# A change to a kernel

A Trainium2 kernel in Tile. Each change is traced through the code before it is run; then its result is given, and at the end why.

## The inputs

From the reference program:

~~~python
D_MODEL = 2048
BATCH = 1
SEQ = 128
DEPTH = 1
DEC_BATCH = 1
DEC_SEQ = 512
PAST_LEN = 128
GRID_W = 64
N_HEADS = 8
QK_NOPE_DIM = 128
ROPE_DIM = 64
V_DIM = 128
KV_RANK = 256
ATTN_W = N_HEADS * V_DIM
CONV_W = D_MODEL - ATTN_W
CONV_K = 3
Q_COLS = N_HEADS * (QK_NOPE_DIM + ROPE_DIM)
IN_COLS = Q_COLS + KV_RANK + ROPE_DIM + 3 * CONV_W
D_FF = -(-8 * D_MODEL // (3 * 256)) * 256
Q_BLOCK = 128
ROPE_THETA = 10000.0
EPS = 1e-6
kernel_name = "hybrid_mla_shortconv_diffusion_step"
_drawn_inputs = setup_inputs
def setup_inputs(seed: int = 0) -> dict:
    key = jax.random.key(seed)
    ks = jax.random.split(key, 24)
    f32 = jnp.float32
    def nrm(k, shape, s=1.0):
        return jax.random.normal(k, shape, f32) * s
    def gain(k, shape):
        return 1.0 + 0.05 * jax.random.normal(k, shape, f32)
    return {
        'x_prompt': nrm(ks[0], (BATCH, SEQ, D_MODEL)),
        'x_sample': nrm(ks[1], (DEC_BATCH, DEC_SEQ, D_MODEL)),
        'cache_ckv': nrm(ks[2], (DEC_BATCH, DEPTH, PAST_LEN, KV_RANK)),
        'cache_krope': nrm(ks[3], (DEC_BATCH, DEPTH, PAST_LEN, ROPE_DIM)),
        'c': nrm(ks[4], (DEC_BATCH, D_MODEL)),
        'c_ctx': nrm(ks[5], (D_MODEL,)),
        'w_ada': nrm(ks[6], (DEPTH, D_MODEL, 6 * D_MODEL), 0.5 * D_MODEL ** -0.5),
        'b_ada': nrm(ks[7], (DEPTH, 6 * D_MODEL), 0.02),
        'g_norm1': gain(ks[8], (DEPTH, D_MODEL)),
        'w_in': nrm(ks[9], (DEPTH, D_MODEL, IN_COLS), D_MODEL ** -0.5),
        'g_kv': gain(ks[10], (DEPTH, KV_RANK)),
        'w_uk': nrm(ks[11], (DEPTH, KV_RANK, N_HEADS, QK_NOPE_DIM), KV_RANK ** -0.5),
        'w_uv': nrm(ks[12], (DEPTH, KV_RANK, N_HEADS, V_DIM), KV_RANK ** -0.5),
        'w_conv': nrm(ks[13], (DEPTH, CONV_K, CONV_W), CONV_K ** -0.5),
        'g_attn_out': gain(ks[14], (DEPTH, ATTN_W)),
        'g_conv_out': gain(ks[15], (DEPTH, CONV_W)),
        'w_out': nrm(ks[16], (DEPTH, D_MODEL, D_MODEL), D_MODEL ** -0.5),
        'g_norm2': gain(ks[17], (DEPTH, D_MODEL)),
        'w_gate_up': nrm(ks[18], (DEPTH, D_MODEL, 2 * D_FF), D_MODEL ** -0.5),
        'w_down': nrm(ks[19], (DEPTH, D_FF, D_MODEL), D_FF ** -0.5),
        'g_final': gain(ks[20], (D_MODEL,)),
    }
def setup_inputs(seed=0):
    import zlib
    import numpy as np
    out = dict(_drawn_inputs(seed))
    spreads = {}
    factors = {'cache_krope': 3.351, 'g_attn_out': 5.654, 'g_conv_out': 5.62, 'g_norm2': 4.099}
    for name, (base, spread) in spreads.items():
        noise = np.random.default_rng([zlib.crc32(name.encode()), seed]).standard_normal(out[name].shape)
        drawn = base * np.exp(spread * noise) if base else spread * noise
        out[name] = __import__('jax').numpy.asarray(drawn.astype(out[name].dtype))
    for name, factor in factors.items():
        out[name] = (out[name] * factor).astype(out[name].dtype)
    return out
~~~

## The kernel

This version passes the check below. Parts that the changes do not touch are left out, as marked.

~~~python
from contextlib import ExitStack
import numpy as np
import concourse.bacc as bacc
import concourse.bass as bass
import concourse.tile as tile
from concourse import mybir
from concourse.bass_utils import run_bass_kernel_spmd
F32 = mybir.dt.float32
F32R = mybir.dt.float32r
AF = mybir.ActivationFunctionType
ALU = mybir.AluOpType
AX = mybir.AxisListType
P = 128
D = 2048
KT = D // P
NH = 8
NOPE = 128
ROPE = 64
KVR = 256
CW = 1024
DFF = 5632
NMID = DFF // P
CHUNK = 4
NU = KT // 4
ND_U = (NMID - CHUNK) // 4
WINDOW = KT // 2
S = 512
C = 128
QK = NOPE + ROPE
SCALE = QK ** -0.5
EPS = 1e-6
GRID_W = 64
NR, NT, ND = 57, 3, 6
NEARLY = 8
GROUPS = [(0,), (1,)] + [(k, k + 1) for k in range(2, KT, 2)]
RATES = (1.3, 0.0, 1.3, 0.0, 0.2)
PRODUCTS = (("p1", 0, "b11", 322), ("p2", 1, "b21", 322), ("p6", 5, "t2", 322), ("p7", 3, "t3", 322),
            ("p4", 2, "t4", 322), ("p5", 4, "n1", 320), ("p3", 6, "b22", 320))
LAG = 1
_OFF = {}
def _columns(*names):
    n = 0
    for name, w in names:
        _OFF[name] = (n, n + w)
        n += w
    return n
NFIRST = _columns(("bada1", 2 * 32), ("g1", 2 * KT), ("gkv", 2), ("ctx", 2 * P), ("ctxkr", P), ("sel", 4))
NCONST = _columns(("bada2", 2 * 64), ("g2", 2 * KT), ("gattn", 8), ("gconv", 8), ("gfin", KT), ("wconv", 24), ("ident", P))
def build(nc, a):
    with tile.TileContext(nc, schedule_with_timeline_sim=True) as tc, ExitStack() as es:
        pool = es.enter_context(tc.tile_pool(name="sb", bufs=1))
        dram = es.enter_context(tc.tile_pool(name="dr", bufs=1, space=bass.MemoryType.DRAM))
        _emit(nc, tc, pool, dram, a)
def _emit(nc, tc, pool, dram, a):
    V, A, T, G = nc.vector, nc.scalar, nc.tensor, nc.gpsimd
    psums = ExitStack()
    psum = psums.enter_context(tc.tile_pool(name="ps", bufs=1, space=bass.MemoryType.PSUM, reuse_waits="tile"))
    def R(dtype=F32, shape=(P, 2, 320), name="r"):
        return pool.tile(list(shape), dtype, name=name, tag="R", bufs=NR)
    def T1(dtype=F32, shape=(P, 2, 320), name="t1"):
        return pool.tile(list(shape), dtype, name=name, tag="T1", bufs=NT)
    def T2(dtype=F32, shape=(P, 2, 320), name="t2"):
        return pool.tile(list(shape), dtype, name=name, tag="T2", bufs=NT)
    def brief(n, name):
        return pool.tile([P, n], F32, name=name, tag="D", bufs=ND)
    def dr(name, shape):
        return dram.tile(list(shape), F32, name=name, tag=name, bufs=1)
    def tagged(tag, shape, bufs, dtype=F32):
        return pool.tile(list(shape), dtype, name=tag, tag=tag, bufs=bufs)
    def small(shape, name, bufs=2):
        return tagged(name, shape, bufs)
    def psA():
        return psum.tile([P, 2, 512], F32, name="psA", tag="psA", bufs=2)
    def psB():
        return psum.tile([P, 512], F32, name="psB", tag="psB", bufs=4)
    def sam(t):
        return t[:, :, 0:256]
    def pro(t):
        return t[:, :, 256:320]
    def row(t):
        return t[:, :, 0:320]
    def two(ap, n):
        return ap.rearrange("p (j n) -> p j n", j=2)
    PARTS = ((0, sam), (1, pro))
    def last_of(engine):
        return next(i for i in reversed(nc.cur_bb.bb.instructions) if i.engine == engine.engine)
    class after:
        def __init__(self, *ins):
            self.c = [tc.issue_after(i) for i in ins]
        def __enter__(self):
            for c in self.c:
                c.__enter__()
        def __exit__(self, *e):
            for c in self.c:
                c.__exit__(*e)
    def split(hi, lo, src):
        A.copy(hi, src)
        return V.tensor_tensor(lo, src, hi.bitcast(F32), op=ALU.subtract)
    def split_mul(hi, lo, src, s):
        A.mul(hi, src, s)
        V.scalar_tensor_tensor(lo, src, s, hi.bitcast(F32), op0=ALU.mult, op1=ALU.subtract)
    def load(src, shape):
        raw = tagged("wr", shape, 2)
        nc.sync.dma_start(raw, src)
        return raw
    def wsplit(raw):
        hi, lo = tagged("wh", raw.shape, 2, F32R), tagged("wl", raw.shape, 2, F32R)
        newest[V] = split(hi, lo, raw).ins
        background(2)
        return hi, lo
    def mm3(out, w, x, first, last, n=320, halves=(0, 1)):
        for i, (p, q) in enumerate(((0, 0), (0, 1), (1, 0))):
            for j in halves:
                newest[T] = T.matmul(out[:, j, 0:n], w[p], x[q][:, j, 0:n], start=first and i == 0, stop=last and i == 2).ins
    def fetch(dst, src):
        with after(newest[nc.sync]):
            newest[nc.sync] = nc.sync.dma_start(dst, src).ins
    newest = {}
    cc = pool.tile([P, KT, 2], F32, name="cc")
    newest[nc.sync] = nc.sync.dma_start(cc, a["cc"]).ins
    const = pool.tile([P, NCONST], F32, name="const")
    const1 = R(F32, (P, NFIRST))
    def cst(name, *dims):
        lo, hi = _OFF[name]
        ap = (const1 if name in ("bada1", "g1", "gkv", "ctx", "ctxkr", "sel") else const)[:, lo:hi]
        if len(dims) == 2:
            ap = ap.rearrange("p (a b) -> p a b", a=dims[0])
        return ap
    ident = cst("ident")
    bada = cst("bada2", 64, 2)
    ones = pool.tile([P, P], F32, name="ones")
    G.memset(ones, 1.0)
    eps = pool.tile([P, 1], F32, name="eps")
    G.memset(eps, EPS)
    sc = pool.tile([P, KT, 2], F32, name="sc")
    scp = R(F32, (P, KT, 32))
    G.memset(scp, 0.0)
    A.activation(sc, cc, AF.Silu)
    A.copy(scp[:, :, 0:2], sc)
    mod1 = pool.tile([P, KT, 2, 2], F32, name="mod1")
    mod2 = pool.tile([P, 64, 2], F32, name="mod2")
    def rstd(ssq, width, halves=(0, 1), out=None, wide=False):
        out = out or R()
        v, t = T2(), T1()
        pa = psA() if wide else None
        ps = {j: pa[:, j, 0:320] if wide else psB()[:, 0:320] for j in halves}
        for j in halves:
            T.matmul(ps[j], ones, ssq[:, j, :], start=True, stop=True)
        for j in halves:
            A.activation(t[:, j, :], ps[j], AF.Ln, bias=eps, scale=1.0 / width)
            V.tensor_scalar(v[:, j, :], ps[j], 1.0 / width, EPS, op0=ALU.mult, op1=ALU.add)
        hs = slice(halves[0], halves[-1] + 1)
        vv, tt, oo = v[:, hs, :], t[:, hs, :], out[:, hs, :]
        A.activation(oo, tt, AF.Exp, scale=-0.5)
        V.tensor_tensor(tt, oo, oo, op=ALU.mult)
        V.scalar_tensor_tensor(tt, tt, -0.5, vv, op0=ALU.mult, op1=ALU.mult)
        V.scalar_tensor_tensor(oo, tt, 1.5, oo, op0=ALU.add, op1=ALU.mult)
        return out
    def add_sq(acc, t, first, e=G):
        if first:
            A.activation(acc, t, AF.Square)
        else:
            q = T2()
            qv = q if len(t.shape) == 3 else q[:, 0, :]
            A.activation(qv, t, AF.Square)
            e.tensor_tensor(acc, acc, qv, op=ALU.add)
    def ada1(g):
        pb = psB()
        for q in range(4):
            if q % 2:
                ws = [R(F32, (P, 2, 256)) for _ in range(2)]
                for i in range(2):
                    fetch(ws[i], a["ada1"][g, q, :, 2 * i:2 * i + 2])
            else:
                w = tagged("wr", (P, 4, 256), 2)
                fetch(w, a["ada1"][g, q])
                ws = [w[:, 0:2], w[:, 2:4]]
            for i in range(2):
                for j in range(4):
                    T.matmul(pb[32 * j:32 * j + 32, 0:P], scp[:, 4 * q + 2 * i + j // 2, :],
                             ws[i][:, j // 2, (j % 2) * P:(j % 2 + 1) * P], start=q + i == 0, stop=q + i == 4)
        if g == 0:
            fetch(const1, a["const1"])
        ev = small([P, 256], "ev", 1)
        A.copy(ev[:, 0:P], pb[:, 0:P])
        T.matmul(pb[:, 256:260], ev[:, 0:P], cst("sel"), start=True, stop=True)
        b = cst("bada1").rearrange("p (s k v) -> p k s v", s=2, v=2)[:, g]
        V.tensor_tensor(mod1[:, g], two(pb[:, 256:260], 2), b, op=ALU.add)
        V.scalar_tensor_tensor(mod1[:, g, 1], mod1[:, g, 1], 1.0, cst("g1", KT, 2)[:, g, :], op0=ALU.add, op1=ALU.mult)
    def ada2(b):
        acc = [brief(512, "acc") for _ in range(2)]
        for q in range(8):
            ws = [brief(512, "aw") for _ in range(2)]
            for kk in range(2):
                nc.sync.dma_start(ws[kk], a["ada2"][b, q, :, kk])
            for kk in range(2):
                k = 2 * q + kk
                with after(newest[V]):
                    for v in range(2):
                        if k == 0:
                            V.tensor_scalar(acc[v], ws[kk], sc[:, k, v:v + 1], None, op0=ALU.mult)
                        else:
                            V.scalar_tensor_tensor(acc[v], ws[kk], sc[:, k, v:v + 1], acc[v],
                                                   op0=ALU.mult, op1=ALU.add)
                yield
        yield
        yield
        with after(newest[T]):
            pb = psB()
            for v in range(2):
                for j in range(4):
                    T.matmul(pb[32 * j:32 * j + 32, v * P:(v + 1) * P], ones[:, 0:32], acc[v][:, j * P:(j + 1) * P],
                             start=True, stop=True)
            ev = small([P, 256], "ev", 1)
            A.copy(ev, pb[:, 0:256])
        yield
        with after(newest[T]):
            for v in range(2):
                T.transpose(pb[:, 256 + v * P:256 + (v + 1) * P], ev[:, v * P:(v + 1) * P], ident)
            col = pb[:, 256:512].rearrange("p (v j x) -> p j v x", v=2, j=4)[:, :, :, 0]
            fs = slice(4 * b, 4 * b + 4)
            V.tensor_tensor(mod2[:, fs, :], col, bada[:, 4 * b:4 * b + 4, :], op=ALU.add)
            if 8 <= b < 12:
                g = cst("g2", KT, 2)[:, 4 * (b - 8):4 * (b - 8) + 4, :]
                V.scalar_tensor_tensor(mod2[:, fs, :], mod2[:, fs, :], 1.0, g, op0=ALU.add, op1=ALU.mult)
    def ada2_steps():
        prev = iter(())
        for b in (0, 1, 2, 3, 4, 8, 5, 9, 6, 10, 7, 11, 12, 13, 14, 15):
            gen = ada2(b)
            for _ in range(16):
                next(gen)
                next(prev, None)
                yield b
            prev = gen
        for _ in prev:
            yield b
    steps = ada2_steps()
    credit = [0.0, 0.0]
    def background(n):
        credit[0] += n * credit[1]
        while credit[0] >= 1:
            credit[0] -= 1
            next(steps, None)
    def rest_of_background():
        for _ in steps:
            pass
    def modulate(xk, sh, sc_):
        hi, lo = R(F32R, (P, 2, 322)), R(F32R, (P, 2, 322))
        for v, f in PARTS:
            split_mul(f(hi), f(lo), f(xk), sc_[:, v:v + 1])
        split(hi[:, :, 320:322], lo[:, :, 320:322], sh.unsqueeze(2).broadcast_to([P, 2, 2]))
        return hi, lo
    def scaled(ps, r, out=None):
        t, c2 = out or T1(), small([P, 2], "c2", 3)
        V.tensor_tensor(t, row(ps), r, op=ALU.mult)
        V.tensor_copy(c2, ps[:, :, 320])
        return t, c2
    def finish(ps, r, out=None):
        t, c2 = scaled(ps, r)
        o = R() if out is None else None
        for v, f in PARTS:
            A.activation(f(o) if out is None else out[v], f(t), AF.Identity, bias=c2[:, v:v + 1])
        return o
    hs = []
    part = [None] * NEARLY
    ssq = R()
    for k in GROUPS[0]:
        ada1(k)
    for gi, ks in enumerate(GROUPS):
        ws = {}
        for k in ks:
            x = T1()
            fetch(x, a["x"][k])
            raw = [R(F32, (P, 4, P)) for _ in range(2)]
            for i in range(2):
                fetch(raw[i], a["w_early"][k][:, 4 * i:4 * i + 4])
            hs.append(modulate(x, mod1[:, k, 0], mod1[:, k, 1]))
            add_sq(ssq, x, k == 0)
            ws[k] = [tagged(n, (P, NEARLY, P), 2, F32R) for n in ("wh", "wl")]
            for i in range(2):
                newest[V] = split(*(t[:, 4 * i:4 * i + 4, :] for t in ws[k]), raw[i]).ins
        if gi + 1 < len(GROUPS):
            for k in GROUPS[gi + 1]:
                ada1(k)
        for m in range(NEARLY):
            ps = psA()
            for k in ks:
                mm3(ps, [t[:, m, :] for t in ws[k]], hs[k], k == ks[0], k == ks[-1], 322)
            if gi == 0:
                part[m] = R(F32, (P, 2, 322))
                V.tensor_copy(part[m], ps[:, :, 0:322])
            else:
                V.tensor_tensor(part[m], ps[:, :, 0:322], part[m], op=ALU.add)
    r1 = rstd(ssq, D)
    nc.sync.dma_start(const, a["const"])
    cos, sin = R(F32, (P, 2, 256)), R(F32, (P, 2, 256))
    nc.sync.dma_start(cos, a["rope"][0])
    nc.sync.dma_start(sin, a["rope"][1])
    def rope(p):
        o, t = R(), T2(F32, (P, 2, 256))
        V.tensor_tensor(sam(o), sam(p), cos, op=ALU.mult)
        for q in range(4):
            i, o_ = 32 * q, 32 * (q ^ 1)
            V.tensor_tensor(t[o_:o_ + 32], sam(p)[i:i + 32], sin[i:i + 32], op=ALU.mult)
        V.tensor_tensor(sam(o), sam(o), t, op=ALU.add)
        A.copy(pro(o), pro(p))
        return o
    ckv_h, ckv_l = [R(F32R, (P, 640)) for _ in range(2)], [R(F32R, (P, 640)) for _ in range(2)]
# ... lines 309 to 313 left out
    def early_ckv():
        ps = [finish(part[i], r1) for i in range(2)]
        q = R()
        add_sq(q, ps[0], True)
        add_sq(q, ps[1], False, V)
        rk = rstd(q, KVR)
        ctx = cst("ctx", 2, P)
        for i in range(2):
            n = T1()
            V.scalar_tensor_tensor(n, ps[i], cst("gkv")[:, i:i + 1], rk, op0=ALU.mult, op1=ALU.mult)
            split(ckv_h[i][:, 0:128], ckv_l[i][:, 0:128], ctx[:, i, :])
            split(two(ckv_h[i][:, 128:640], 256), two(ckv_l[i][:, 128:640], 256), sam(n))
            A.copy(two(ckvp[:, i, :], 64), pro(n))
        nc.scalar.dma_start(a["o_ckv"], ckvp)
    def early_kr():
        ko = rope(finish(part[2], r1))
        split(kr_h[:, 0:128], kr_l[:, 0:128], cst("ctxkr"))
        split(two(kr_h[:, 128:640], 256), two(kr_l[:, 128:640], 256), sam(ko))
        for i in range(2):
            G.memset(krp[i], 0.0)
            A.copy(two(krp[i][64 * i:64 * i + 64, :], 64), pro(ko)[64 * i:64 * i + 64])
        nc.scalar.dma_start(a["o_kr"], krp[0][0:64, :])
    def early_qr():
        qr.append(rope(finish(part[3 + len(qr)], r1)))
    def early_qn():
        qn.append(finish(part[7], r1))
    early = [early_ckv, early_kr, early_qr, early_qr, early_qr, early_qr, early_qn]
    def proj(w, xs, pieces=(0, 1), n=320):
        ps = psA()
        lo, hi = 8 * pieces[0], 8 * pieces[-1] + 8
        raw = load(w[:, lo:hi], (P, hi - lo, P))
        for k in range(hi - lo):
            if k % 8 == 0:
                ws = wsplit(raw[:, k:k + 8, :])
            mm3(ps, [t[:, k % 8, :] for t in ws], xs[k], k == 0, k == hi - lo - 1, n)
        return ps
    def seq(t):
        return two(t[:, 0:S], 256), two(t[:, S:640], 64)
    credit[1] = RATES[0]
    wcv = cst("wconv", 8, 3)
    conv = [dr(f"conv{c}", (P, 640)) for c in range(8)]
    cssq = R()
    for c in range(8):
        z, y = T2(F32, (P, 640)), T2(F32, (P, 640))
        finish(proj(a["w_rest"][3 * c], hs, n=322), r1, seq(z))
        t, c2 = scaled(proj(a["w_rest"][3 * c + 1], hs, n=322), r1)
        for v, f in PARTS:
            V.scalar_tensor_tensor(seq(z)[v], f(t), c2[:, v:v + 1], seq(z)[v], op0=ALU.add, op1=ALU.mult)
        A.mul(y, z, wcv[:, c, 1:2])
        for lo, hi in ((0, S), (S, 640)):
            V.scalar_tensor_tensor(y[:, lo + 1:hi], z[:, lo:hi - 1], wcv[:, c, 0:1], y[:, lo + 1:hi],
                                   op0=ALU.mult, op1=ALU.add)
            V.scalar_tensor_tensor(y[:, lo:hi - 1], z[:, lo + 1:hi], wcv[:, c, 2:3], y[:, lo:hi - 1],
                                   op0=ALU.mult, op1=ALU.add)
        t, c2 = scaled(proj(a["w_rest"][3 * c + 2], hs, n=322), r1, R())
        for v, f in PARTS:
            V.scalar_tensor_tensor(f(t), f(t), c2[:, v:v + 1], seq(y)[v], op0=ALU.add, op1=ALU.mult)
        nc.scalar.dma_start(two(conv[c], 320), t)
        if early:
            early.pop(0)()
# ... lines 374 to 378 left out
    def kv_pair(pr):
        raw = load(a["w_kv"][pr], (P, 2, 2, 256))
        both = wsplit(raw)
        uk, uv = [t[:, 0] for t in both], [t[:, 1] for t in both]
        pk = R(F32, (P, 5, C))
        def keys(e):
            cs = slice(e * P, (e + 1) * P)
            ps = psA()
            for r in range(2):
                mm3(ps, [t[:, r, cs] for t in uk], (two(ckv_h[r], 320), two(ckv_l[r], 320)), r == 0, r == 1)
            kh, kl = R(F32R), R(F32R)
            split(kh, kl, row(ps))
# ... lines 391 to 418 left out
    def q_split(h):
        pr, e = h // 2, h % 2
        qh, ql, qs = R(F32R, (P, S)), R(F32R, (P, S)), R(F32R, (P, S))
        split_mul(two(qh, 256), two(ql, 256), sam(qn[h]), SCALE)
        a0, b0 = 64 * e, 64 * (1 - e)
        split_mul(two(qs[a0:a0 + 64, :], 256), two(qs[b0:b0 + 64, :], 256), sam(qr[pr])[a0:a0 + 64], SCALE)
        qp = small([P, C], "qnp")
        A.mul(two(qp, 64), pro(qn[h]), SCALE)
        return qh, ql, qs, qp
    anchor = []
    def softmax(s, p):
        nm, sm = small([P, 1], "nm", 3), small([P, 1], "sm", 3)
        i = V.tensor_reduce(nm, s, axis=AX.XY if len(s.shape) == 3 else AX.X, op=ALU.max, negate=True)
        anchor[:] = [A.activation(p, s, AF.Exp, bias=nm, accum_out=sm).ins, i.ins]
        V.reciprocal(sm, sm)
        V.tensor_scalar(p, p, sm, None, op0=ALU.mult)
# ... lines 435 to 484 left out
    def gain(t, g):
        hl = R(F32R), R(F32R)
        split_mul(*hl, t, g)
        return hl
# ... lines 489 to 511 left out
    def add_gated(ps, r, m):
        t = T1()
        V.tensor_tensor(t, row(ps), r, op=ALU.mult)
        for v, f in PARTS:
            V.scalar_tensor_tensor(f(x1[m]), f(t), mod2[:, m, v:v + 1], f(x1[m]), op0=ALU.mult, op1=ALU.add)
# ... lines 517 to 519 left out
    with after(*late):
# ... lines 521 to 525 left out
        for m in range(KT):
# ... lines 527 to 533 left out
            if m == 12:
                with after(newest[T]):
                    ra = rstd(assq, CW, out=assq)
    del nv
    def splits(xs, n, wide):
        (b1, b2), e = xs, G if wide else V
        ta, tb = T1(F32, (P, 2, n)), T2(F32, (P, 2, n))
        e.tensor_tensor(ta[:, 0], b1[:, 1], b2[:, 1], op=ALU.subtract)
        e.tensor_tensor(ta[:, 1], b1[:, 1], b1[:, 0], op=ALU.subtract)
        e.tensor_tensor(tb[:, 0], b2[:, 1], ta[:, 1], op=ALU.subtract)
        e.tensor_tensor(tb[:, 1], b2[:, 0], tb[:, 0], op=ALU.subtract)
        out = {}
        one = R(F32R, (P, 2, n))
        split(one[:, 0], one[:, 1], b1[:, 0])
        out["b11"] = one[:, 0], one[:, 1]
        for t, names in ((b2, ("b21", "b22")), (ta, ("t3", "n1")), (tb, ("t2", "t4"))):
            hi, lo = R(F32R, (P, 2, n)), R(F32R, (P, 2, n))
            split(hi, lo, t)
            for k, name in enumerate(names):
                out[name] = hi[:, k], lo[:, k]
        return out
    ssq = R()
# ... lines 556 to 558 left out
    for m in range(KT):
        add_gated(proj(a["w_out"][m], na, (1,)), ra, m)
        add_sq(ssq, x1[m], m == 0, G if m < KT - 2 else V)
        u = (T1 if m % 2 else T2)(F32, (P, 2, 322))
        for v, f in PARTS:
            A.mul(f(u), f(x1[m]), mod2[:, 32 + m, v:v + 1])
        G.tensor_copy(u[:, 0, 320:322], mod2[:, 16 + m, :])
        G.memset(u[:, 1, 320:322], 0.0)
        nc.scalar.dma_start(two(x1d[m], 320), x1[m])
        us.append(u)
        if m % 2:
            hs.append(splits(us, 322, False))
            us = []
    del na, x1
    r2 = rstd(ssq, D, wide=True)
    psums.close()
    psum = psums.enter_context(tc.tile_pool(name="ps8", bufs=1, space=bass.MemoryType.PSUM, reuse_waits="tile"))
    def psB():
        return psum.tile([P, 512], F32, name="bank", tag="bank", bufs=8)
    def weights(src):
        q = tagged("wr", (P, 2, 8, P), 2)
        nc.sync.dma_start(q[:, :, 0:4, :], src)
        V.tensor_tensor(q[:, :, 4:6, :], q[:, :, 1:4:2, :], q[:, :, 0:1, :].broadcast_to([P, 2, 2, P]), op=ALU.add)
        V.tensor_tensor(q[:, :, 6, :], q[:, :, 5, :], q[:, :, 1, :], op=ALU.add)
        V.tensor_tensor(q[:, :, 7, :], q[:, :, 6, :], q[:, :, 2, :], op=ALU.add)
        hi, lo = tagged("wh", (P, 2, 7, P), 2, F32R), tagged("wl", (P, 2, 7, P), 2, F32R)
        newest[V] = split(hi, lo, q[:, :, 1:8, :]).ins
        background(2)
        return hi, lo
    def seven(units):
        ps = {}
        for u, (src, xs) in enumerate(units):
            w = weights(src)
            for name, i, x, n in PRODUCTS:
                if u == 0:
                    ps[name] = psB()
                n = min(n, xs[0][x][0].shape[-1])
                for kp in range(2):
                    for t, (p, q) in enumerate(((0, 0), (0, 1), (1, 0))):
                        newest[T] = T.matmul(ps[name][:, 0:n], w[p][:, kp, i, :], xs[kp][x][q][:, 0:n],
                                             start=u + kp + t == 0, stop=u == len(units) - 1 and kp + t == 3).ins
        return ps
    mid = [dr(f"mid{i}", (P, 640)) for i in range(NMID)]
    credit[1] = RATES[4]
    for i in range(NMID):
        ps = seven([(a["w_gu"][i, u], hs[2 * u:2 * u + 2]) for u in range(NU)])
        e0, e1 = T1(F32, (P, 2, 322)), T2(F32, (P, 2, 322))
        g, up = T1(F32, (P, 2, 322)), T2(F32, (P, 2, 322))
        t, u2, u3, u4 = e0[:, 0], e0[:, 1], e1[:, 0], e1[:, 1, 0:320]
        A.copy(t, ps["p1"][:, 0:322])
        V.tensor_tensor(g[:, 0], ps["p2"][:, 0:322], t, op=ALU.add)
        V.tensor_tensor(u2, t, ps["p6"][:, 0:322], op=ALU.subtract)
        V.tensor_tensor(u3, u2, ps["p7"][:, 0:322], op=ALU.subtract)
        V.tensor_tensor(up[:, 0], ps["p4"][:, 0:322], u3, op=ALU.subtract)
        V.tensor_tensor(u4, u2[:, 0:320], ps["p5"][:, 0:320], op=ALU.subtract)
        V.tensor_tensor(up[:, 1, 0:320], ps["p5"][:, 0:320], u3[:, 0:320], op=ALU.subtract)
        V.tensor_tensor(g[:, 1, 0:320], ps["p3"][:, 0:320], u4, op=ALU.add)
        G.tensor_tensor(row(g), row(g), r2, op=ALU.mult)
        G.tensor_tensor(row(up), row(up), r2, op=ALU.mult)
        for v, f in PARTS:
            A.activation(f(g), f(g), AF.Silu, bias=g[:, 0, 320 + v:321 + v])
            V.scalar_tensor_tensor(f(up), f(up), up[:, 0, 320 + v:321 + v], f(g), op0=ALU.add, op1=ALU.mult)
        nc.scalar.dma_start(two(mid[i], 320), row(up))
    del hs, r2
    rest_of_background()
    y = [[dr(f"y{mp}_{i}", (P, 640)) for i in range(2)] for mp in range(KT // 2)]
    there = {}
    visits = 2 * (ND_U - 1) + WINDOW
    for n in range(visits):
        mp = n % (KT // 2)
        first = n < KT // 2
        if n % 2 == 0 and n // 2 < ND_U:
            xs = []
            for k in range(2):
                bs = T1(), T2()
                for e in range(2):
                    nc.sync.dma_start(bs[e], two(mid[4 * (n // 2) + 2 * k + e], 320))
                xs.append(splits(bs, 320, True))
            there[n // 2] = xs
        units = [u for u in there if 2 * u <= n < 2 * u + WINDOW]
        ps = seven([(a["w_down"][u, n - 2 * u], there[u]) for u in units])
        for u in units:
            if n == 2 * u + WINDOW - 1:
                del there[u]
        ps = {k: p[:, 0:320] for k, p in ps.items()}
        ya, yb = T1(), T2()
        t, u2, u3, u4 = (brief(320, x) for x in ("e0", "e1", "e2", "e3"))
        A.copy(t, ps["p1"])
        V.tensor_tensor(u2, t, ps["p6"], op=ALU.subtract)
        if first:
            V.tensor_tensor(ya[:, 0], ps["p2"], t, op=ALU.add)
        else:
            for i, yt in enumerate((ya, yb)):
                nc.sync.dma_start(yt, two(y[mp][i], 320))
            G.tensor_tensor(ya[:, 0], ya[:, 0], t, op=ALU.add)
            V.tensor_tensor(ya[:, 0], ps["p2"], ya[:, 0], op=ALU.add)
        V.tensor_tensor(u3, u2, ps["p7"], op=ALU.subtract)
        if first:
            V.tensor_tensor(yb[:, 0], ps["p4"], u3, op=ALU.subtract)
            V.tensor_tensor(yb[:, 1], ps["p5"], u3, op=ALU.subtract)
            V.tensor_tensor(u4, u2, ps["p5"], op=ALU.subtract)
            V.tensor_tensor(ya[:, 1], ps["p3"], u4, op=ALU.add)
        else:
            G.tensor_tensor(yb, yb, u3.unsqueeze(1).broadcast_to([P, 2, 320]), op=ALU.subtract)
            V.tensor_tensor(u4, u2, ps["p5"], op=ALU.subtract)
            V.tensor_tensor(yb[:, 0], ps["p4"], yb[:, 0], op=ALU.add)
            V.tensor_tensor(yb[:, 1], ps["p5"], yb[:, 1], op=ALU.add)
            G.tensor_tensor(ya[:, 1], ya[:, 1], u4, op=ALU.add)
            V.tensor_tensor(ya[:, 1], ps["p3"], ya[:, 1], op=ALU.add)
        for i, yt in enumerate((ya, yb)):
            nc.scalar.dma_start(two(y[mp][i], 320), yt)
    x1 = [None] * KT
    for n in range(visits - KT // 2, visits):
        for i in range(2):
            m = 2 * (n % (KT // 2)) + i
            x1[m], t = R(), (T1 if i else T2)()
            nc.sync.dma_start(x1[m], two(x1d[m], 320))
            nc.sync.dma_start(t, two(y[m // 2][i], 320))
            for v, f in PARTS:
                V.scalar_tensor_tensor(f(x1[m]), f(t), mod2[:, 48 + m, v:v + 1], f(x1[m]), op0=ALU.mult, op1=ALU.add)
    mids = []
    for i in range(CHUNK):
        t = (T1 if i % 2 else T2)()
        nc.sync.dma_start(t, two(mid[NMID - CHUNK + i], 320))
        mids.append((R(F32R), R(F32R)))
        split(*mids[i], t)
    ws = []
    for mp in range(8):
        raw = tagged("wr", (P, 2, CHUNK, P), 2)
        nc.sync.dma_start(raw, a["w_tail"][mp])
        for e in range(2):
            ws.append((R(F32R, (P, CHUNK, P)), R(F32R, (P, CHUNK, P))))
            split(*ws[-1], raw[:, e])
    def rstd_tokens(ssq, n):
        ps, c = psB(), n // P
        v, t, y = (small([P, 3], s)[:, 0:c] for s in ("rv", "rt", "ry"))
        col = ps[:, n:n + c]
        for i in range(c):
            T.matmul(col[:, i:i + 1], ssq[:, i * P:(i + 1) * P], ones[:, 0:1], start=True, stop=True)
        A.activation(t, col, AF.Sqrt, bias=eps, scale=1.0 / D)
        V.tensor_scalar(v, col, 1.0 / D, EPS, op0=ALU.mult, op1=ALU.add)
        V.reciprocal(y, t)
        V.tensor_tensor(t, y, y, op=ALU.mult)
        V.scalar_tensor_tensor(t, t, -0.5, v, op0=ALU.mult, op1=ALU.mult)
        V.scalar_tensor_tensor(y, t, 1.5, y, op0=ALU.add, op1=ALU.mult)
        for i in range(c):
            T.matmul(ps[:, i * P:(i + 1) * P], y[:, i:i + 1].broadcast_to([P, P]), ident, start=True, stop=True)
        return ps[:, 0:n]
    def out_y(ms, cs, n, off, rf):
        o = brief(len(ms) * n, "o").rearrange("p (m n) -> p m n", m=len(ms))
        for i, m in enumerate(ms):
            V.scalar_tensor_tensor(two(o[:, i], n // 2), x1[m][:, :, cs], cst("gfin")[:, m:m + 1], two(rf, n // 2),
                                   op0=ALU.mult, op1=ALU.mult)
        nc.sync.dma_start(a["o_y"][:, ms[0]:ms[-1] + 1, off:off + n], o)
    rf = None
    for c0, c1, off in ((128, 320, 0), (0, 128, 384)):
        n = 2 * (c1 - c0)
        fssq = brief(n, "fssq")
        for m in range(KT):
            pb = psB()
            for kk in range(CHUNK):
                for i, (p, q) in enumerate(((0, 0), (0, 1), (1, 0))):
                    T.matmul(two(pb[:, 0:n], n // 2), ws[m][p][:, kk, :], mids[kk][q][:, :, c0:c1],
                             start=kk + i == 0, stop=kk == CHUNK - 1 and i == 2)
            newest[T] = last_of(T)
            for v, lo, hi in ((0, c0, min(c1, 256)), (1, 256, c1)):
                if lo < hi:
                    xo = x1[m][:, :, lo:hi]
                    V.scalar_tensor_tensor(xo, two(pb[:, 0:n], n // 2)[:, :, lo - c0:hi - c0], mod2[:, 48 + m, v:v + 1], xo,
                                           op0=ALU.mult, op1=ALU.add)
            sq = two(fssq if m == 0 else T2(F32, (P, n)), n // 2)
            A.activation(sq, x1[m][:, :, c0:c1], AF.Square)
            newest[V] = last_of(V)
            if m:
                e = V if m > KT - 3 else G
                e.tensor_tensor(two(fssq, n // 2), two(fssq, n // 2), sq, op=ALU.add)
            if off and m == 2:
                with after(newest[T]):
                    rf = rstd_tokens(last, 384)
            if off and 4 <= m < KT - 2:
                with after(newest[V]):
                    for i in range((m - 4) * KT // 10, (m - 3) * KT // 10):
                        out_y([i], slice(128, 320), 384, 0, rf)
        last = fssq
    rf = rstd_tokens(last, 256)
    for ms in ([0], [1], [2, 3], [4, 5], [6, 7], [8, 9], [10, 11], [12, 13], [14], [15]):
        out_y(ms, slice(0, 128), 256, 384, rf)
    psums.close()
def _cols(w, m):
    return np.ascontiguousarray(w.reshape(KT, P, m, P).transpose(2, 1, 0, 3))
def _blocks(w):
    return np.stack([w[..., 0, 1, :], w[..., 0, 0, :], w[..., 1, 0, :], w[..., 1, 1, :]], axis=-2)
def _feat(v):
    return v.reshape(-1, P).T
def _select():
    s = np.zeros((P, 4), np.float32)
    for j in range(4):
        for v in range(2):
            s[32 * j + v, 2 * (j % 2) + v] = 1.0
    return s
def _tables():
    rows = S // GRID_W
    row = np.repeat(np.arange(rows, dtype=np.float32), GRID_W)
    col = np.tile(np.arange(GRID_W, dtype=np.float32), rows)
    nf = ROPE // 4
    inv = np.float32(10000.0) ** (-np.arange(nf, dtype=np.float32) / np.float32(nf))
    ang = np.concatenate([row[:, None] * inv, col[:, None] * inv], axis=-1).astype(np.float32)
    cos, sin = np.cos(ang).T, np.sin(ang).T
    return np.ascontiguousarray(np.stack([np.concatenate([cos] * 4), np.concatenate([sin, -sin] * 2)])
                                .reshape(2, P, 2, 256).astype(np.float32))
def _arrays(i):
    i = {k: np.asarray(v) for k, v in i.items()}
    d = {}
    xs, xp = i["x_sample"][0], i["x_prompt"][0]
    x = np.concatenate([xs[:256], xp[:64], xs[256:], xp[64:]])
    d["x"] = np.ascontiguousarray(x.T.reshape(KT, P, 2, 320))
    dup = lambda v: np.repeat(_feat(v)[:, :, None], 2, axis=2).reshape(P, -1)
    ctxT = i["cache_ckv"][0, 0].T
    krT = i["cache_krope"][0, 0].T
# ... lines 778 to 787 left out
        np.eye(P, dtype=np.float32),
# ... lines 789 to 818 left out
_OUTS = {"o_y": (P, KT, S + C), "o_ckv": (P, 2, C), "o_kr": (ROPE, C)}
def kernel(**inputs):
    arrays = _arrays(inputs)
    nc = bacc.Bacc("TRN2", target_bir_lowering=False, num_devices=1, dynamic_dma_scratch_size=1024)
    aps = {n: nc.dram_tensor(n, v.shape, F32, kind="ExternalInput").ap() for n, v in arrays.items()}
    for n, s in _OUTS.items():
        aps[n] = nc.dram_tensor(n, s, F32, kind="ExternalOutput").ap()
# ... lines 826 to 835 left out
~~~

## The check

Each version is built for the chip and then run in the instruction-level simulator with its race detector on. The run must end, and the outputs must be finite and agree with the reference within bounds. A version can fail by a data race, a semaphore race, a deadlock, NaN or inf, wrong values, a read of memory that it has not written, or a refusal by the build. The simulator fills memory that was never written with NaN and refuses most reads of bytes that still belong to an earlier tile. Tile gives a tile its slot at its first write; tiles of one tag take their slots in the order in which the code first writes them, while other ready work may be reordered; a deadlock over slots is found when the kernel is built.

## Change 1, to the kernel above

~~~diff
--- before.py
+++ after.py
@@ -30,7 +30,10 @@
 SCALE = QK ** -0.5
 EPS = 1e-6
 GRID_W = 64
-NR, NT, ND = 57, 3, 6
+NR = 57
+FIRST = dict(T1=4, T2=3, D=6, wr=4, wh=3, wl=3)
+SECOND = dict(T1=3, T2=2, D=2, wr=2, wh=3, wl=3)
+THIRD = dict(T1=4, T2=4, D=10, wr=3)
 NEARLY = 8
 GROUPS = [(0,), (1,)] + [(k, k + 1) for k in range(2, KT, 2)]
 RATES = (1.3, 0.0, 1.3, 0.0, 0.2)
@@ -53,20 +56,21 @@
         _emit(nc, tc, pool, dram, a)
 def _emit(nc, tc, pool, dram, a):
     V, A, T, G = nc.vector, nc.scalar, nc.tensor, nc.gpsimd
-    psums = ExitStack()
+    brief_pools, psums = ExitStack(), ExitStack()
+    bpool, bufs = brief_pools.enter_context(tc.tile_pool(name="first", bufs=1, reuse_waits="tile")), FIRST
     psum = psums.enter_context(tc.tile_pool(name="ps", bufs=1, space=bass.MemoryType.PSUM, reuse_waits="tile"))
     def R(dtype=F32, shape=(P, 2, 320), name="r"):
         return pool.tile(list(shape), dtype, name=name, tag="R", bufs=NR)
     def T1(dtype=F32, shape=(P, 2, 320), name="t1"):
-        return pool.tile(list(shape), dtype, name=name, tag="T1", bufs=NT)
+        return bpool.tile(list(shape), dtype, name=name, tag="T1", bufs=bufs["T1"])
     def T2(dtype=F32, shape=(P, 2, 320), name="t2"):
-        return pool.tile(list(shape), dtype, name=name, tag="T2", bufs=NT)
+        return bpool.tile(list(shape), dtype, name=name, tag="T2", bufs=bufs["T2"])
     def brief(n, name):
-        return pool.tile([P, n], F32, name=name, tag="D", bufs=ND)
+        return bpool.tile([P, n], F32, name=name, tag="D", bufs=bufs["D"])
     def dr(name, shape):
         return dram.tile(list(shape), F32, name=name, tag=name, bufs=1)
-    def tagged(tag, shape, bufs, dtype=F32):
-        return pool.tile(list(shape), dtype, name=tag, tag=tag, bufs=bufs)
+    def tagged(tag, shape, n=None, dtype=F32):
+        return bpool.tile(list(shape), dtype, name=tag, tag=tag, bufs=n or bufs[tag])
     def small(shape, name, bufs=2):
         return tagged(name, shape, bufs)
     def psA():
@@ -100,11 +104,11 @@
         A.mul(hi, src, s)
         V.scalar_tensor_tensor(lo, src, s, hi.bitcast(F32), op0=ALU.mult, op1=ALU.subtract)
     def load(src, shape):
-        raw = tagged("wr", shape, 2)
+        raw = tagged("wr", shape)
         nc.sync.dma_start(raw, src)
         return raw
     def wsplit(raw):
-        hi, lo = tagged("wh", raw.shape, 2, F32R), tagged("wl", raw.shape, 2, F32R)
+        hi, lo = tagged("wh", raw.shape, dtype=F32R), tagged("wl", raw.shape, dtype=F32R)
         newest[V] = split(hi, lo, raw).ins
         background(2)
         return hi, lo
@@ -172,7 +176,7 @@
                 for i in range(2):
                     fetch(ws[i], a["ada1"][g, q, :, 2 * i:2 * i + 2])
             else:
-                w = tagged("wr", (P, 4, 256), 2)
+                w = tagged("wr", (P, 4, 256))
                 fetch(w, a["ada1"][g, q])
                 ws = [w[:, 0:2], w[:, 2:4]]
             for i in range(2):
@@ -181,7 +185,7 @@
                              ws[i][:, j // 2, (j % 2) * P:(j % 2 + 1) * P], start=q + i == 0, stop=q + i == 4)
         if g == 0:
             fetch(const1, a["const1"])
-        ev = small([P, 256], "ev", 1)
+        ev = T2(F32, (P, 256), "ev")
         A.copy(ev[:, 0:P], pb[:, 0:P])
         T.matmul(pb[:, 256:260], ev[:, 0:P], cst("sel"), start=True, stop=True)
         b = cst("bada1").rearrange("p (s k v) -> p k s v", s=2, v=2)[:, g]
@@ -190,7 +194,7 @@
     def ada2(b):
         acc = [brief(512, "acc") for _ in range(2)]
         for q in range(8):
-            ws = [brief(512, "aw") for _ in range(2)]
+            ws = [T1(F32, (P, 512), "aw") if bufs is SECOND else brief(512, "aw") for _ in range(2)]
             for kk in range(2):
                 nc.sync.dma_start(ws[kk], a["ada2"][b, q, :, kk])
             for kk in range(2):
@@ -211,7 +215,7 @@
                 for j in range(4):
                     T.matmul(pb[32 * j:32 * j + 32, v * P:(v + 1) * P], ones[:, 0:32], acc[v][:, j * P:(j + 1) * P],
                              start=True, stop=True)
-            ev = small([P, 256], "ev", 1)
+            ev = T2(F32, (P, 256), "ev")
             A.copy(ev, pb[:, 0:256])
         yield
         with after(newest[T]):
@@ -223,10 +227,13 @@
             if 8 <= b < 12:
                 g = cst("g2", KT, 2)[:, 4 * (b - 8):4 * (b - 8) + 4, :]
                 V.scalar_tensor_tensor(mod2[:, fs, :], mod2[:, fs, :], 1.0, g, op0=ALU.add, op1=ALU.mult)
-    def ada2_steps():
+    def ada2_steps(blocks, overlap=True):
         prev = iter(())
-        for b in (0, 1, 2, 3, 4, 8, 5, 9, 6, 10, 7, 11, 12, 13, 14, 15):
+        for b in blocks:
             gen = ada2(b)
+            if not overlap:
+                yield from gen
+                continue
             for _ in range(16):
                 next(gen)
                 next(prev, None)
@@ -234,7 +241,7 @@
             prev = gen
         for _ in prev:
             yield b
-    steps = ada2_steps()
+    steps = ada2_steps((0, 1, 2, 3, 4, 8, 5, 9, 6, 10, 7, 11))
     credit = [0.0, 0.0]
     def background(n):
         credit[0] += n * credit[1]
@@ -271,14 +278,11 @@
         for k in ks:
             x = T1()
             fetch(x, a["x"][k])
-            raw = [R(F32, (P, 4, P)) for _ in range(2)]
-            for i in range(2):
-                fetch(raw[i], a["w_early"][k][:, 4 * i:4 * i + 4])
+            raw = tagged("wr", (P, NEARLY, P))
+            fetch(raw, a["w_early"][k])
             hs.append(modulate(x, mod1[:, k, 0], mod1[:, k, 1]))
             add_sq(ssq, x, k == 0)
-            ws[k] = [tagged(n, (P, NEARLY, P), 2, F32R) for n in ("wh", "wl")]
-            for i in range(2):
-                newest[V] = split(*(t[:, 4 * i:4 * i + 4, :] for t in ws[k]), raw[i]).ins
+            ws[k] = wsplit(raw)
         if gi + 1 < len(GROUPS):
             for k in GROUPS[gi + 1]:
                 ada1(k)
@@ -340,12 +344,11 @@
     early = [early_ckv, early_kr, early_qr, early_qr, early_qr, early_qr, early_qn]
     def proj(w, xs, pieces=(0, 1), n=320):
         ps = psA()
-        lo, hi = 8 * pieces[0], 8 * pieces[-1] + 8
-        raw = load(w[:, lo:hi], (P, hi - lo, P))
-        for k in range(hi - lo):
-            if k % 8 == 0:
-                ws = wsplit(raw[:, k:k + 8, :])
-            mm3(ps, [t[:, k % 8, :] for t in ws], xs[k], k == 0, k == hi - lo - 1, n)
+        for i in pieces:
+            ws = wsplit(load(w[:, 8 * i:8 * i + 8], (P, 8, P)))
+            for k in range(8):
+                mm3(ps, [t[:, k, :] for t in ws], xs[8 * (i - pieces[0]) + k], k == 0 and i == pieces[0],
+                    k == 7 and i == pieces[-1], n)
         return ps
     def seq(t):
         return two(t[:, 0:S], 256), two(t[:, S:640], 64)
@@ -573,18 +576,19 @@
     r2 = rstd(ssq, D, wide=True)
     psums.close()
     psum = psums.enter_context(tc.tile_pool(name="ps8", bufs=1, space=bass.MemoryType.PSUM, reuse_waits="tile"))
+    rest_of_background()
+    brief_pools.close()
+    steps = ada2_steps((12, 13, 14, 15), False)
+    bpool, bufs = brief_pools.enter_context(tc.tile_pool(name="second", bufs=1, reuse_waits="tile")), SECOND
     def psB():
         return psum.tile([P, 512], F32, name="bank", tag="bank", bufs=8)
     def weights(src):
-        q = tagged("wr", (P, 2, 8, P), 2)
+        q = tagged("wr", (P, 2, 8, P))
         nc.sync.dma_start(q[:, :, 0:4, :], src)
         V.tensor_tensor(q[:, :, 4:6, :], q[:, :, 1:4:2, :], q[:, :, 0:1, :].broadcast_to([P, 2, 2, P]), op=ALU.add)
         V.tensor_tensor(q[:, :, 6, :], q[:, :, 5, :], q[:, :, 1, :], op=ALU.add)
         V.tensor_tensor(q[:, :, 7, :], q[:, :, 6, :], q[:, :, 2, :], op=ALU.add)
-        hi, lo = tagged("wh", (P, 2, 7, P), 2, F32R), tagged("wl", (P, 2, 7, P), 2, F32R)
-        newest[V] = split(hi, lo, q[:, :, 1:8, :]).ins
-        background(2)
-        return hi, lo
+        return wsplit(q[:, :, 1:8, :])
     def seven(units):
         ps = {}
         for u, (src, xs) in enumerate(units):
@@ -602,12 +606,11 @@
     credit[1] = RATES[4]
     for i in range(NMID):
         ps = seven([(a["w_gu"][i, u], hs[2 * u:2 * u + 2]) for u in range(NU)])
-        e0, e1 = T1(F32, (P, 2, 322)), T2(F32, (P, 2, 322))
-        g, up = T1(F32, (P, 2, 322)), T2(F32, (P, 2, 322))
-        t, u2, u3, u4 = e0[:, 0], e0[:, 1], e1[:, 0], e1[:, 1, 0:320]
-        A.copy(t, ps["p1"][:, 0:322])
-        V.tensor_tensor(g[:, 0], ps["p2"][:, 0:322], t, op=ALU.add)
-        V.tensor_tensor(u2, t, ps["p6"][:, 0:322], op=ALU.subtract)
+        e, g, up = T1(F32, (P, 2, 322)), T1(F32, (P, 2, 322)), T2(F32, (P, 2, 322))
+        u2, u3, u4 = e[:, 0], e[:, 1], e[:, 0, 0:320]
+        A.copy(u2, ps["p1"][:, 0:322])
+        V.tensor_tensor(g[:, 0], ps["p2"][:, 0:322], u2, op=ALU.add)
+        V.tensor_tensor(u2, u2, ps["p6"][:, 0:322], op=ALU.subtract)
         V.tensor_tensor(u3, u2, ps["p7"][:, 0:322], op=ALU.subtract)
         V.tensor_tensor(up[:, 0], ps["p4"][:, 0:322], u3, op=ALU.subtract)
         V.tensor_tensor(u4, u2[:, 0:320], ps["p5"][:, 0:320], op=ALU.subtract)
@@ -641,32 +644,22 @@
             if n == 2 * u + WINDOW - 1:
                 del there[u]
         ps = {k: p[:, 0:320] for k, p in ps.items()}
-        ya, yb = T1(), T2()
-        t, u2, u3, u4 = (brief(320, x) for x in ("e0", "e1", "e2", "e3"))
-        A.copy(t, ps["p1"])
-        V.tensor_tensor(u2, t, ps["p6"], op=ALU.subtract)
-        if first:
-            V.tensor_tensor(ya[:, 0], ps["p2"], t, op=ALU.add)
-        else:
-            for i, yt in enumerate((ya, yb)):
-                nc.sync.dma_start(yt, two(y[mp][i], 320))
-            G.tensor_tensor(ya[:, 0], ya[:, 0], t, op=ALU.add)
-            V.tensor_tensor(ya[:, 0], ps["p2"], ya[:, 0], op=ALU.add)
+        u2, u3, ya, yb = brief(320, "u2"), brief(320, "u3"), T1(), T2()
+        A.copy(u2, ps["p1"])
+        V.tensor_tensor(ya[:, 0], ps["p2"], u2, op=ALU.add)
+        V.tensor_tensor(u2, u2, ps["p6"], op=ALU.subtract)
         V.tensor_tensor(u3, u2, ps["p7"], op=ALU.subtract)
-        if first:
-            V.tensor_tensor(yb[:, 0], ps["p4"], u3, op=ALU.subtract)
-            V.tensor_tensor(yb[:, 1], ps["p5"], u3, op=ALU.subtract)
-            V.tensor_tensor(u4, u2, ps["p5"], op=ALU.subtract)
-            V.tensor_tensor(ya[:, 1], ps["p3"], u4, op=ALU.add)
-        else:
-            G.tensor_tensor(yb, yb, u3.unsqueeze(1).broadcast_to([P, 2, 320]), op=ALU.subtract)
-            V.tensor_tensor(u4, u2, ps["p5"], op=ALU.subtract)
-            V.tensor_tensor(yb[:, 0], ps["p4"], yb[:, 0], op=ALU.add)
-            V.tensor_tensor(yb[:, 1], ps["p5"], yb[:, 1], op=ALU.add)
-            G.tensor_tensor(ya[:, 1], ya[:, 1], u4, op=ALU.add)
-            V.tensor_tensor(ya[:, 1], ps["p3"], ya[:, 1], op=ALU.add)
+        V.tensor_tensor(yb[:, 0], ps["p4"], u3, op=ALU.subtract)
+        V.tensor_tensor(u2, u2, ps["p5"], op=ALU.subtract)
+        V.tensor_tensor(yb[:, 1], ps["p5"], u3, op=ALU.subtract)
+        V.tensor_tensor(ya[:, 1], ps["p3"], u2, op=ALU.add)
         for i, yt in enumerate((ya, yb)):
-            nc.scalar.dma_start(two(y[mp][i], 320), yt)
+            if first:
+                nc.gpsimd.dma_start(two(y[mp][i], 320), yt)
+            else:
+                nc.gpsimd.dma_start(two(y[mp][i], 320), yt, accum_op=ALU.add)
+    brief_pools.close()
+    bpool, bufs = brief_pools.enter_context(tc.tile_pool(name="third", bufs=1, reuse_waits="tile")), THIRD
     x1 = [None] * KT
     for n in range(visits - KT // 2, visits):
         for i in range(2):
@@ -684,7 +677,7 @@
         split(*mids[i], t)
     ws = []
     for mp in range(8):
-        raw = tagged("wr", (P, 2, CHUNK, P), 2)
+        raw = tagged("wr", (P, 2, CHUNK, P))
         nc.sync.dma_start(raw, a["w_tail"][mp])
         for e in range(2):
             ws.append((R(F32R, (P, CHUNK, P)), R(F32R, (P, CHUNK, P))))
@@ -744,6 +737,7 @@
     for ms in ([0], [1], [2, 3], [4, 5], [6, 7], [8, 9], [10, 11], [12, 13], [14], [15]):
         out_y(ms, slice(0, 128), 256, 384, rf)
     psums.close()
+    brief_pools.close()
 def _cols(w, m):
     return np.ascontiguousarray(w.reshape(KT, P, m, P).transpose(2, 1, 0, 3))
 def _blocks(w):
~~~

### Trace

1. The hunks in order.
- `NT`, `ND` become the dicts `FIRST`, `SECOND`, `THIRD`; `NR` stays 57.
- A second SBUF pool `bpool` carries T1, T2, D, wr, wh, wl and the small tiles.
- `load`, `wsplit` and `tagged` take counts from `bufs`.
- `ev` moves to T2 in `ada1` and `ada2`; `aw` moves to T1 in the second phase.
- `ada2_steps` takes blocks and `overlap`; the first list stops at block 11.
- The early loop uses one wr tile and `wsplit`.
- `proj` loads 8 k at a time.
- After `psums.close()` come `rest_of_background()`, a pool change, and new steps for 12 to 15.
- `weights` ends in `wsplit`.
- The gate loop folds e0, e1 into one `e`.
- The down loop stores `y` by `nc.gpsimd.dma_start`, with `accum_op=ALU.add` after the first visit.
- Pool "third" is opened, and closed at the end.

2. Names. `bpool`, `bufs` and `steps` are locals of `_emit`, and `T1`, `tagged` and `background` read them as closures, so a rebinding reaches them. `small(shape, name, bufs=2)` passes its own number as `n`. THIRD has no wh or wl; after it opens, only `tagged("wr", ...)`, T1, T2, `brief` and `small` appear, and tail splits go to R. No key is missing.

3. Space, in bytes per partition, with 32-byte rounding. R: 57 × 2592 = 147744. const 1376, cc 128, ones 512, eps 32, sc 128, mod1 256, mod2 512: fixed sum 150688. Old brief tags: 6 × 2592 + 6 × 2048 + 2 × 8192 + 4 × 7168 + 1024 = 73920, plus smalls. FIRST: 7 × 2592 + 12288 + 4 × 4096 + 6 × 4096 = 71392, plus the same smalls, so less than before. SECOND: 5 × 2592 + 2 × 2048 + 2 × 8192 + 6 × 7168 = 76448, with no small tile. The sum is 227136, against 229376 less the 1024 of `dynamic_dma_scratch_size`, 228352. It fits by about 1100 on the printed tiles. THIRD is near 8 × 2560 + 10 × 2048 + 3 × 4096 = 53248. It fits.

4. Early loop. `fetch(raw, a["w_early"][k])` reads the 8 columns that two slices of 4 read before. `wsplit` calls `background(2)` with `credit[1]` at 0.0, so no step runs. wh has three slots; a group holds two, the next group's first takes the third, and its second waits for matmuls already emitted. Closed.

5. `proj`. For pieces (0, 1), i=0 uses xs[0..7] and i=1 uses xs[8..15]; start is true only at i=0, k=0, stop only at i=1, k=7. For (1,), `8 * (i - pieces[0]) + k` gives xs[0..7]. There is one `wsplit` per 8 k, as before, so the rhythm of background steps is unchanged.

6. Does `rest_of_background()` meet a live `ada2` in the wrong PSUM pool? It runs after `psum` is rebound to "ps8" but before the new `def psB`, so a remaining `psB()` would ask for tag psB with 4 banks beside 8 of tag bank. The tail of block 11 decides. `A.mul(f(u), f(x1[m]), mod2[:, 32 + m, v:v + 1])` at m=15 reads column 47, written at the end of block 11. The starting version passes with the same count of `background` steps, and block 11's tail advances once per step in both forms, by `next(prev, None)` there and `for _ in prev: yield b` here. That read needs the write emitted by then, or it would be a read of memory that was not written. So block 11 is finished and the call emits nothing more. Closed by the m=15 read. Whether an unseen line uses the yielded b cannot be told.

7. `ev` on T2 in FIRST. In the conv loop z, y and one `ev` may be live: three slots, three tiles. `ev` lives from step 3 to step 4 of the following block (mod 16). The conv loop makes 48 × 2.6 = 124.8, so 124 steps, 12 mod 16: no `ev` stays live at its end. Inside early functions only `rope`'s t, or `rstd`'s v, or a square is needed, which leaves room beside an `ev`. The T2 use of left-out lines is unseen.

8. SECOND, gate loop. Each `wsplit` adds 2 × 0.2 = 0.4 credit, 176 calls make about 70 steps; `ada2` needs about 20 per block, 80 in all, and the rest runs in `rest_of_background()` after the loop. D has two slots, both `acc`; with `yield from gen` the next block's `acc` follows the previous transposes. T1 has three: aw0, aw1, then e in the third, g in aw0's slot, already read. aw1's read comes at most three `wsplit` calls later, fewer than the four of one i, so only one e, g pair intervenes. A later aw DMA waits for older e and g, whose inputs precede it on the sync queue, so no cycle forms. T2 has up and `ev`: two. The `pb` bank is the eighth beside seven products. Blocks 12 to 15 write mod2[48..63], first read after the down loop. Closed.

9. Folded gate arithmetic. u2 = p1; g0 = p2 + u2; u2 = u2 - p6; u3 = u2 - p7 in e[:, 1]; up0 = p4 - u3; u4 overwrites u2[0:320] with u2 - p5; up1 = p5 - u3; g1 = p3 + u4. Nothing reads u2 after u4 overwrites it. Equal to the old sums. Each op has one PSUM input, as the Trainium skill's PSUM page requires of VectorE.

10. Down loop. u2 and u3 fill D's two slots after all `acc` are gone. `splits(bs, 320, True)` has bs1 and tb live on T2, two slots, and bs0 and ta on T1. ya0 = p2 + p1, yb0 = p4 - u3, yb1 = p5 - u3, ya1 = p3 + (u2 - p5): the old first branch. R: at an even n four units live, 4 × 14 = 56 of 57, as before.

11. Accumulating DMA. Visits are n = 0..25, mp = n % 8. n=0 stores y[0], n=8 and n=16 add, n=24 adds last. Is n=8's add ordered after n=0's store? The Trainium skill's DMA page says queue order does not order two DMAs, and an accumulate must wait for the earlier semaphore. Both write DRAM tile `y[mp][i]`, whose accesses are tracked, so write-after-write gives that wait; the final `nc.sync.dma_start(t, two(y[m // 2][i], 320))` is a tracked read after write. Accumulate from GpSimd is the legal side. Each element is named once per DMA.

12. Does the small descriptor scratch hold these DMAs? A [128, 640] store is 128 or 256 runs, about 9 to 17 descriptors per engine. 1024 bytes over 16 partitions is 1024 descriptors of 16 bytes, 64 per engine. One DMA fits. How the builder throttles several is not stated.

13. Pool changes. `reuse_waits="tile"` makes new tiles wait for old ones' releases. `x1`, `r1`, `ones`, `eps` and `const` are in `pool`, and no printed line reads a FIRST tile after the close. "first" closes while "ps8" is open, but they are different memories.

14. Weighing. No certain fault appears. The riskiest new access is the accumulate into `y[mp][i]`, closed by the dependency on the DRAM tile written at `two(y[mp][i], 320)`. What remains open is the margin of about 1100 bytes in SECOND and the small scratch under new GpSimd DMAs. The forecast is a pass.

Verdict before the run: it passes the check (chance of passing: 77 in 100).

### Result

The version passed the check.

## Why change 1 passed

A near version deadlocked:

~~~text
DeadlockException: Deadlock detected!
Tile acc_13585 (needed by I-13591, InstTensorScalarPtr from kernel.py::205) is waiting for a slot of tag 'D' of pool 'second' (bufs=2); all of that tag's slots are held by acc_11229, acc_11230.
Tile t1_13798 (needed by I-13801, InstTensorTensor from kernel.py::609) is waiting for a slot of tag 'T1' of pool 'second' (bufs=3); all of that tag's slots are held by aw_13587, aw_13588, t1_13797.
[cut]
~~~

From that version to this one:

~~~diff
--- before.py
+++ after.py
@@ -228,8 +228,11 @@
                 g = cst("g2", KT, 2)[:, 4 * (b - 8):4 * (b - 8) + 4, :]
                 V.scalar_tensor_tensor(mod2[:, fs, :], mod2[:, fs, :], 1.0, g, op0=ALU.add, op1=ALU.mult)
-    def ada2_steps(blocks):
+    def ada2_steps(blocks, overlap=True):
         prev = iter(())
         for b in blocks:
             gen = ada2(b)
+            if not overlap:
+                yield from gen
+                continue
             for _ in range(16):
                 next(gen)
@@ -576,5 +579,5 @@
     rest_of_background()
     brief_pools.close()
-    steps = ada2_steps((12, 13, 14, 15))
+    steps = ada2_steps((12, 13, 14, 15), False)
     bpool, bufs = brief_pools.enter_context(tc.tile_pool(name="second", bufs=1, reuse_waits="tile")), SECOND
     def psB():
~~~

The change cuts tag D of pool "second" to two slots, exactly the two `acc` tiles of one `ada2` block. It could most easily have broken where one block follows another. `steps = ada2_steps((12, 13, 14, 15), False)` takes `yield from gen`, so the old block's matmuls on `acc[v]` and its transposes are emitted before the next block writes its `acc`.

The near version differs only in lacking `overlap`. There the new block's first step writes `acc` before the third `next(prev, None)` emits the old block's matmuls. The message shows it: acc_13585 waits for tag D, held by acc_11229 and acc_11230. aw_13587 and aw_13588 then keep T1 slots, since their first readers are the blocked `acc` writes; t1_13797 (likely `e`) has the third, and t1_13798 (likely `g`) gets none. The old matmuls stand later in TensorE's order, behind `newest[T]`; that work likely needs the blocked evacuations (part of the message is cut). The starting kernel overlapped too, but had `ND` = 6 slots: four `acc` and two `aw`.

The rule comes from the message and the stated slot order: a slot must not be awaited by a write emitted ahead of the old tile's last reader when that reader depends on the write.

The trace in hindsight. The forecast was right. Step 8 decided it, with "with `yield from gen` the next block's `acc` follows the previous transposes"; it did not work out the overlapping order that fails. Step 8 is false in "80 in all": each block yields 16 + 2 + 1 = 19 times, 76 in all, still more than the about 70 steps of the loop, so the conclusion stands. The tile sums of step 3 and steps 9, 10 and 11 recount correctly. The pass settles for this build and simulator the margin of about 1100 bytes, the unseen T2 uses of step 7 and the small scratch of step 12, whose per-engine split was a guess. Step 6 partly leaned on the starting version's pass and left-out lines. Accumulation on a chip is not run.

To carry over. When a generator that interleaves two blocks of work gets fewer slots for a tag, count the tiles live across the hand-over, and where they exceed the slots check that the old block's last reader is emitted before the new block's first write of that tag.
